# A change to a kernel

A Trainium2 kernel in raw Bass. Each change is traced through the code before it is run; then its result is given, and at the end why.

## The inputs

From the reference program:

~~~python
D_MODEL = 1024
BATCH = 1
SEQ = 512
DEPTH = 2
HEAD_DIM = 64
NSA_HEADS = 16
NSA_GROUPS = 2
NSA_HPG = NSA_HEADS // NSA_GROUPS
NSA_WIDTH = NSA_HEADS * HEAD_DIM
CMP_BLOCK = 32
CMP_STRIDE = 16
CMP_HIDDEN = 2 * HEAD_DIM
SEL_BLOCK = 64
SEL_TOPK = 8
WINDOW = 512
SEL_Q_BLOCK = 64
FOX_HEADS = 16
FOX_WIDTH = FOX_HEADS * HEAD_DIM
Q_BLOCK = 128
ROPE_THETA = 10000.0
RMS_EPS = 1e-6
NEG_INF = -1e30
FORCED_SCORE = 1e4
SPLITS = (
    NSA_WIDTH,
    3 * 2 * NSA_GROUPS * HEAD_DIM,
    3 * NSA_HEADS,
    NSA_WIDTH,
    FOX_WIDTH,
    FOX_WIDTH,
    FOX_WIDTH,
    FOX_HEADS,
    FOX_WIDTH,
    2 * D_MODEL,
)
IN_COLS = sum(SPLITS)
kernel_name = 'nsa_fox_gated_hybrid'
_drawn_inputs = setup_inputs
def setup_inputs(seed: int = 0) -> dict:
    key = jax.random.key(seed)
    ks = jax.random.split(key, 14)
    f32 = jnp.float32
    def nrm(k, shape, scale):
        return jax.random.normal(k, shape, f32) * scale
    return {
        'x': nrm(ks[0], (BATCH, SEQ, D_MODEL), 1.0),
        'norm_g': 1.0 + nrm(ks[1], (DEPTH, D_MODEL), 0.01),
        'w_in': nrm(ks[2], (DEPTH, D_MODEL, IN_COLS), D_MODEL ** -0.5),
        'b_forget': jax.random.uniform(ks[3], (DEPTH, FOX_HEADS), f32, 1.0, 5.0),
        'cmp_pe_k': nrm(ks[4], (DEPTH, CMP_BLOCK, HEAD_DIM), 0.1),
        'cmp_w1_k': nrm(ks[5], (DEPTH, CMP_BLOCK * HEAD_DIM, CMP_HIDDEN), (CMP_BLOCK * HEAD_DIM) ** -0.5),
        'cmp_w2_k': nrm(ks[6], (DEPTH, CMP_HIDDEN, HEAD_DIM), CMP_HIDDEN ** -0.5),
        'cmp_pe_v': nrm(ks[7], (DEPTH, CMP_BLOCK, HEAD_DIM), 0.1),
        'cmp_w1_v': nrm(ks[8], (DEPTH, CMP_BLOCK * HEAD_DIM, CMP_HIDDEN), (CMP_BLOCK * HEAD_DIM) ** -0.5),
        'cmp_w2_v': nrm(ks[9], (DEPTH, CMP_HIDDEN, HEAD_DIM), CMP_HIDDEN ** -0.5),
        'w_proj_nsa': nrm(ks[10], (DEPTH, NSA_WIDTH, D_MODEL), NSA_WIDTH ** -0.5),
        'w_proj_fox': nrm(ks[11], (DEPTH, FOX_WIDTH, D_MODEL), FOX_WIDTH ** -0.5),
        'w_out': nrm(ks[12], (DEPTH, D_MODEL, D_MODEL), D_MODEL ** -0.5),
        'final_g': 1.0 + nrm(ks[13], (D_MODEL,), 0.01),
    }
def setup_inputs(seed=0):
    import zlib
    import numpy as np
    out = dict(_drawn_inputs(seed))
    spreads = {}
    factors = {'norm_g': 8.0,
     'cmp_pe_k': 8.0,
     'cmp_w1_k': 2.826,
     'cmp_w2_k': 2.778,
     'cmp_pe_v': 4.951,
     'final_g': 5.485}
    for name, (base, spread) in spreads.items():
        noise = np.random.default_rng([zlib.crc32(name.encode()), seed]).standard_normal(out[name].shape)
        drawn = base * np.exp(spread * noise) if base else spread * noise
        out[name] = __import__('jax').numpy.asarray(drawn.astype(out[name].dtype))
    for name, factor in factors.items():
        out[name] = (out[name] * factor).astype(out[name].dtype)
    return out
~~~

## The kernel

This version passes the check below. Parts that the changes do not touch are left out, as marked.

~~~python
from contextlib import ExitStack
import numpy as np
import concourse.bass as bass
from concourse import mybir
F32 = mybir.dt.float32
F32R = mybir.dt.float32r
ALU = mybir.AluOpType
ACT = mybir.ActivationFunctionType
AX_X = mybir.AxisListType.X
P = 128
T = 512
D = 1024
# ... lines 13 to 15 left out
PAIRS = HEADS // 2
GROUPS = 2
KT = D // P
QT = T // P
# ... lines 20 to 30 left out
C_G = C_KV + 3 * 2 * GROUPS * HD
C_ZA = C_G + 3 * HEADS
C_QB = C_ZA + D
C_KB = C_QB + D
C_VB = C_KB + D
C_F = C_VB + D
C_ZB = C_F + HEADS
C_RA = C_ZB + D
C_RB = C_RA + D
IN_COLS = C_RB + D
KV_UNITS = [(C_KV, P), (C_KV + P, P), (C_G, 3 * HEADS), (C_F, HEADS),
            (C_KV + 2 * P, P), (C_QA, P), (C_KV + 4 * P, P), (C_KV + 3 * P, P), (C_KV + 5 * P, P), (C_ZA, P)]
U_CYCLE, U_MERGE, U_OUT, U_ALL = 10, 56, 88, 96
CYCLE_STEPS = 24
S_ALL = CYCLE_STEPS * PAIRS
A_ALL = 6 * PAIRS
SM_RING = 4
CB_PARTS = 10
C_PLACE = 2 * CJ * P + 2 * HD + GROUPS * T + 2 * CJ * GROUPS * N_PAD + 4 * GROUPS * N_PAD
GAINS, PLACES = (DEPTH + 1) * KT, 2 * DEPTH * CJ
LAG_SCALE, LAG_TURN, LAG_PT, LAG_PV = 1, 2, 3, 4
PT_COLS = 3 * 384 + T
def spread(total, busy):
    level = 0.0
    while sum(max(0.0, level - b) for b in busy) < total:
        level += 0.05
    cum, done = [], 0.0
    for b in busy:
        done += max(0.0, level - b)
# ... lines 60 to 75 stand in the diff
        self.begin, self.end = {}, []
        for u in range(6):
# ... lines 78 to 83 stand in the diff
        self.next_g = g if next_g is None else next_g
        self.plan = Plan(last)
        self.half = l * (U_ALL // 2) + U_CYCLE // 2 + 3 * i
        self.nsa, self.fox = Pair(True, l, i, g), Pair(False, l, i, g)
    def unit(self, u):
        return self.half + u // 2, u % 2
    def step(self, s):
        if s < 0:
            return None if self.first else (Pair(False, self.l, self.i - 1, self.g), 8 + s)
        if s < 16:
            return self.nsa, s
        if s < CYCLE_STEPS:
            return self.fox, s - 16
        return None if self.last else (Pair(True, self.l, self.i + 1, self.next_g), s - CYCLE_STEPS)
class Pair:
    def __init__(self, nsa, l, i, group):
        self.nsa, self.l, self.i, self.g = nsa, l, i, group
        self.steps = 16 if nsa else 8
        self.b = 0 if nsa else 1
        self.s0 = l * S_ALL + CYCLE_STEPS * i + (0 if nsa else 16)
# ... lines 104 to 109 stand in the diff
        return [(h, h, None) for h in range(2)]
def bass_trunk(nc, x, norm_g, w_in, b_forget, pe_k, w1_k, w2_k, pe_v, w1_v, w2_v, w_nsa, w_fox,
               w_out, final_g, rope_c, rope_s, out):
    ctx = ExitStack()
    with ctx:
        scope = [ctx]
        def sb(name, shape, dt=F32):
            return scope[-1].enter_context(nc.sbuf_tensor(name, shape, dt))
        def psum(name, shape):
            return ctx.enter_context(nc.psum_tensor(name, shape, F32))
        def sem(name):
            return ctx.enter_context(nc.semaphore(name))
        u_hi = sb("u_hi", [P, KT, T], F32R)
        u_lo = sb("u_lo", [P, KT, T], F32R)
        rstd = sb("rstd", [P, T])
        w_raw = sb("w_raw", [P, 2, KT, P])
        w_hi = sb("w_hi", [P, 2, KT, P], F32R)
        w_lo = sb("w_lo", [P, 2, KT, P], F32R)
        cosT = sb("cosT", [P, T])
        sinT = sb("sinT", [P, T])
        causal = sb("causal", [P, T])
        cmp_mask = sb("cmp_mask", [P, QT, 2, N_PAD])
        ident = sb("ident", [P, P])
        ones = sb("ones", [P, P])
        q_nsa = sb("q_nsa", [P, 2, T], F32R)
        q_fox = sb("q_fox", [P, 2, 2, T], F32R)
        v_raw = sb("v_raw", [P, T])
        kcb = sb("kcb", [P, GROUPS, 2 * N_PAD])
        vcb = sb("vcb", [P, GROUPS, 2, P], F32R)
# ... lines 139 to 145 left out
        row_max = sb("row_max", [P, SM_RING])
        row_sum = sb("row_sum", [P, SM_RING])
        row_inv = sb("row_inv", [P, SM_RING])
        with ExitStack() as own_place:
            scope.append(own_place)
            y_all = [sb(f"y_all{n}", [P, PAIRS, T]) for n in range(2)]
            scope.pop()
        with ExitStack() as own_place:
            scope.append(own_place)
# ... lines 155 to 157 left out
        with ExitStack() as own_place:
            scope.append(own_place)
# ... lines 160 to 171 left out
        with ExitStack() as own_place:
            scope.append(own_place)
            xT = sb("xT", [P, KT, T])
            scope.pop()
        with ExitStack() as own:
            scope.append(own)
# ... lines 178 to 182 left out
            prob = sb("prob", [P, SM_RING, T])
            kf_hi = sb("kf_hi", [P, 2, T], F32R)
            kf_lo = sb("kf_lo", [P, 2, T], F32R)
            kk_hi = sb("kk_hi", [P, 2, 2, T], F32R)
            kk_lo = sb("kk_lo", [P, 2, 2, T], F32R)
# ... lines 188 to 199 left out
        with ExitStack() as own:
            scope.append(own)
# ... lines 202 to 212 left out
        with ExitStack() as own:
            scope.append(own)
# ... lines 215 to 218 left out
            yt_lo.append(sb("yt_lo1", [P, KT, T], F32R))
            m_sum = sb("m_sum", [P, 2, T])
            scope.pop()
        with ExitStack() as own:
            scope.append(own)
# ... lines 224 to 237 left out
        scores = [psum(f"scores{n}", [P, T]) for n in range(2)]
# ... lines 239 to 241 left out
        x_banks = turned + scores
# ... lines 243 to 306 left out
        s_mm = sem("s_mm")
        s_max = sem("s_max")
# ... lines 309 to 313 left out
        pt_lo_done = sem("pt_lo_done")
# ... lines 315 to 355 left out
        kv_widths = [w for _, w in KV_UNITS]
# ... lines 357 to 362 left out
        def cycles(eng, l, body, unrolled=False):
# ... lines 364 to 373 left out
            body(Cycle(l, PAIRS - 1, 1, last=True))
        def keys(pair, stream):
            if pair.nsa:
                return kk_hi[:, pair.g, stream], kk_lo[:, pair.g, stream]
            return kf_hi[:, stream], kf_lo[:, stream]
# ... lines 379 to 384 left out
        def x_late(h):
            return o_nat[:, 2 * h:2 * h + 2, LATE:D], scores[h][:, :].rearrange("p (q c) -> p q c", q=2)
# ... lines 387 to 398 left out
        def turned_tiles(s, qt):
            bank = turned[s % 2][:, 0:P * (qt + 1)]
            return bank if qt == 0 else bank.rearrange("p (k c) -> p k c", k=qt + 1)
        block = ctx.enter_context(nc.Block())
        @block.sync
        def _(sp):
            def load(src, l, col, width, half, par, free=None):
                sp.wait_ge(w_lo_done, 2 * half + par + 1 if free is None else free)
                apart(sp)
                sp.dma_start(w_raw[:, par:par + 1, :, 0:width],
                             src[:, bass.ds(l, 1), :, bass.ds(col, width)]).then_inc(w_landed[par], 16)
# ... lines 410 to 423 left out
            for l in range(DEPTH):
# ... lines 425 to 430 left out
                for to, n in ((gf_raw[:, :, 0:3 * HEADS], 2), (gf_raw[:, :, 3 * HEADS:GF], 3)):
                    col, width = KV_UNITS[n]
                    sp.dma_start(to.unsqueeze(1), w_view[:, bass.ds(l, 1), :, bass.ds(col, width)]
# ... lines 434 to 451 left out
                half, last = base + U_CYCLE // 2 + 3 * (PAIRS - 1), P * (PAIRS - 1)
                load(w_view, l, C_QB + last, P, half, 0)
                load(w_view, l, C_KB + last, P, half, 1)
                load(w_view, l, C_VB + last, P, half + 1, 0)
                load(w_view, l, C_ZB + last, P, half + 1, 1)
# ... lines 457 to 481 left out
        def _(pool):
# ... lines 483 to 509 left out
            def rotate(l, n, src, to=q_rope):
# ... lines 511 to 516 left out
                pool.tensor_tensor(to[:, :], src[:, :], cosT[:, :], ALU.mult).then_inc(rope_parts, 1)
# ... lines 518 to 522 left out
                pool.tensor_tensor(to[:, :], to[:, :], q_swap[:, :], ALU.add).then_inc(rope_done, 1)
# ... lines 524 to 529 left out
                pool.wait_ge(cmp_dve, 4 * m + 4)
                apart(pool)
                inv = pc_inv[:, :].rearrange("p (q h) -> p q h", h=2)
                pool.tensor_tensor(inv, inv, gates[:, :, bass.ds(2 * i, 2)], ALU.mult).then_inc(cmp_pool, 1)
                pool.wait_ge(cmp_pool, 3 * m + 2)
                apart(pool)
                pool.tensor_tensor(pc[:, :, :], pc[:, :, :], pc_inv[:, :].unsqueeze(2).broadcast_to(
                    [P, 2 * QT, N_PAD]), ALU.mult).then_inc(cmp_pool, 1)
            def gate_output(pair):
                pool.wait_ge(o_read, 2 * pair.r + 3)
                apart(pool)
                pool.wait_ge(z_done, pair.r + 2)
                apart(pool)
                y = y_all[0 if pair.nsa else 1][:, bass.ds(pair.i, 1), :]
                pool.tensor_tensor(y, y, z_silu[:, pair.b:pair.b + 1, :], ALU.mult).then_inc(y_mul, 1)
            def q_sin(c):
                pool.wait_ge(swap_done, c + 1)
                apart(pool)
                pool.tensor_tensor(q_swap[:, :], q_swap[:, :], sinT[:, :], ALU.mult).then_inc(rope_parts, 1)
            def q_sum(c):
                pool.wait_ge(rope_parts, 2 * (c + 1))
                apart(pool)
                pool.tensor_tensor(q_rope[:, :], q_rope[:, :], q_swap[:, :], ALU.add).then_inc(rope_done, 1)
            def bias_of(pair):
                pool.wait_ge(s_mm, pair.s0 - 15)
                apart(pool)
                for h in range(2):
                    first = HD * (1 - h)
                    pool.dma_start(kf_lo[first:first + 2, h, :],
# ... lines 559 to 566 stand in the diff
                if branch is None:
                    ins = pool.tensor_scalar(p, p, row_inv[:, ring:ring + 1], None, ALU.mult)
                else:
                    gate = gates[:, qt, bass.ds(2 * pair.i + HEADS * branch + h, 1)]
                    ins = pool.tensor_scalar(p, p, row_inv[:, ring:ring + 1], gate, ALU.mult, ALU.mult)
                ins.then_inc(s_scaled, 1)
            def body(cycle):
                plan, l, i = cycle.plan, cycle.l, cycle.i
                todo = {}
                def at(slot, what):
                    todo.setdefault(slot, []).append(what)
                at(0, lambda: bias_of(cycle.fox))
                at(2, lambda: compressed_shift(cycle.nsa.m))
                at(4, lambda: compressed_scale(cycle.nsa.m, i))
                if not cycle.first:
                    at(LAG_PV + 2, lambda: gate_output(Pair(False, l, i - 1, cycle.g)))
                at(CYCLE_STEPS + 1 if cycle.last else 16 + LAG_PV + 2, lambda: gate_output(cycle.nsa))
                if cycle.last:
                    at(CYCLE_STEPS + LAG_PV, lambda: gate_output(cycle.fox))
                else:
                    at(plan.end[2] + 4, lambda: q_sin(l * 10 + 3 + i))
                    at(plan.end[2] + 5, lambda: q_sum(l * 10 + 3 + i))
                for s in range(max([plan.slots] + [k + 1 for k in todo])):
                    if s < plan.slots and s - LAG_SCALE < CYCLE_STEPS and cycle.step(s - LAG_SCALE):
                        scale_step(*cycle.step(s - LAG_SCALE))
                    for what in todo.get(s, []):
                        what()
            for l in range(DEPTH):
                pool.wait_ge(x_odd, X_ACT)
# ... lines 596 to 627 left out
        def _(act):
            elsewhere = [0]
            def split_hi(half, par, width=P, wait=True):
# ... lines 631 to 633 left out
                act.activation(w_hi[:, par, :, 0:width], w_raw[:, par, :, 0:width],
# ... lines 635 to 644 left out
            def root(n):
                act.wait_ge(var_done, n + 1)
                to = rstd_t if n == 0 else rstd
                act.activation(to[:, :], to[:, :], ACT.Sqrt).then_inc(std_done, 1)
            def swap_copy(c, places=range(4), c_prev=True, src=q_raw):
# ... lines 650 to 653 left out
                for n in places:
                    to = 32 * (n ^ 1)
                    ins = act.activation(q_swap[to:to + 32, :], src[32 * n:32 * n + 32, :], ACT.Copy)
# ... lines 657 to 683 left out
            def k_round(src, places, waits):
                for s, value in waits:
                    act.wait_ge(s, value)
                for h, (b, stream) in enumerate(places):
                    for rows in (own(h), other(h)):
                        ins = act.activation(kk_hi[rows, b, stream, :], src[own(h), :], ACT.Copy)
                ins.then_inc(part_hi_done, 1)
            def v_round(n, to):
                act.wait_ge(v_turned, n + 1)
                act.activation(to, misc[:, :].rearrange("p (k s d) -> p s k d", k=QT, s=2),
# ... lines 694 to 702 left out
            def body(cycle):
                plan, l, i, nsa, fox = cycle.plan, cycle.l, cycle.i, cycle.nsa, cycle.fox
                todo = {}
                def at(slot, what):
                    todo.setdefault(slot, []).append(what)
                for slot, units in plan.begin.items():
                    for u in units:
                        at(slot, lambda u=u: split_hi(*cycle.unit(u + 1)))
                qk = 2 * (l * PAIRS + i)
                if cycle.first or cycle.last:
                    at(plan.end[0] + 2, lambda: qf_round([(qk_raw_done, qk + 1), (s_mm, nsa.s0 + 1)], (0,)))
                    at(plan.end[0] + 3, lambda: qf_round([], (1,)))
                else:
                    at(plan.end[0] + 2, lambda: qf_round([(qk_raw_done, qk + 1), (s_mm, nsa.s0 + 1)]))
                if cycle.last:
                    at(plan.end[1] + 2, lambda: kf_round([(qk_raw_done, qk + 2)], (0,)))
                    at(plan.end[1] + 3, lambda: kf_round([], (1,)))
                else:
                    at(plan.end[1] + 2, lambda: kf_round([(qk_raw_done, qk + 2)]))
                c = l * 10 + 3 + i
                if not cycle.last:
                    for lag, what in ((2, lambda: swap_copy(c, (0, 1))),
                                      (3, lambda: swap_copy(c, (2, 3))),
                                      (6, lambda: q_round((0,), [(rope_done, c + 1), (s_mm, fox.s0 + 1)])),
                                      (7, lambda: q_round((1,), []))):
                        at(plan.end[2] + lag, what)
                v, z = (2, 3) if cycle.last else (3, 4)
                at(plan.end[v] + 3, lambda: v_round(l * 10 + 2 + i, v_fox[:, :, :, 0:HD]))
                at(plan.end[z] + 2, lambda: z_tanh_of(fox.r, 1))
                if not cycle.first:
# ... lines 733 to 747 stand in the diff
                def lower_half(pair, h):
                    act.wait_ge(pv_mm, pair.a0 + pair.steps // QT // 2 * (h + 1))
                    act.activation(o_low[:, h, :], o_pair[HD:2 * HD, :], ACT.Copy, scale=0.5).then_inc(o_low_done, 1)
                if not cycle.first:
                    before = Pair(False, l, i - 1, cycle.g)
                    at(0, lambda: lower_half(before, 0))
                    at(LAG_PV, lambda: lower_half(before, 1))
                at(8 + LAG_PV, lambda: lower_half(nsa, 0))
                at(16 + LAG_PV, lambda: lower_half(nsa, 1))
                if cycle.last:
                    at(CYCLE_STEPS, lambda: lower_half(fox, 0))
                    at(CYCLE_STEPS + LAG_PV, lambda: lower_half(fox, 1))
                    at(plan.end[4] + 3, lambda: gate_tanh(l, 0, 0))
                if cycle.first:
                    at(1, lambda: z_tanh_of(2 * PAIRS * l, 0))
                m = nsa.m
                def cmp_exponent():
                    act.wait_ge(cmp_pool, 3 * m + 1)
                    act.activation(pc[:, :, :], pc[:, :, :], ACT.Exp, scale=SCALE).then_inc(cmp_exp, 1)
                def cmp_copy():
                    act.wait_ge(cmp_turned, m + 1)
                    act.activation(pc_t[0:2 * N_PAD, :], misc[0:2 * N_PAD, :], ACT.Copy).then_inc(cmp_pt_hi, 1)
                at(3, cmp_exponent)
                at(6, cmp_copy)
                for s in range(max([plan.slots] + [k + 1 for k in todo])):
                    if s < CYCLE_STEPS:
                        exp_step(*cycle.step(s))
                    if s < plan.slots and s - LAG_TURN < CYCLE_STEPS and cycle.step(s - LAG_TURN):
                        hi_step(*cycle.step(s - LAG_TURN))
# ... lines 777 to 787 left out
            for k in range(0, KT, 2):
                last = k == KT - 2
                for own_k in (k, k + 1) if last else (k + 1,):
# ... lines 791 to 794 left out
                if last:
# ... lines 796 to 799 left out
                act.wait_ge(x_odd, X_ACT if last else k // 2 + 1)
# ... lines 801 to 815 left out
            for to, src in ((cosT[:, :], rope_c), (sinT[:, :], rope_s)):
                act.dma_start(to, src).then_inc(rope_landed, 16)
# ... lines 818 to 975 left out
        def _(dve):
            def split_lo(half, par, width=P):
                dve.wait_ge(w_hi_done, 2 * half + par + 1)
                dve.tensor_tensor(w_lo[:, par, :, 0:width], w_raw[:, par, :, 0:width],
                                  w_hi[:, par, :, 0:width], ALU.subtract).then_inc(w_lo_done, 1)
# ... lines 981 to 994 left out
            def variance(n):
                dve.wait_ge(sq_summed, QT - 1 + n)
                dve.wait_ge(row_squared, 2)
                to, src = (rstd_t, squared) if n == 0 else (rstd, misc)
                dve.tensor_scalar(to[:, :], src[:, :], 1.0 / D, EPS, ALU.mult, ALU.add).then_inc(var_done, 1)
            def inverse_root(n):
                dve.wait_ge(std_done, n + 1)
                to = rstd_t if n == 0 else rstd
                dve.reciprocal(to[:, :], to[:, :]).then_inc(rstd_t_done, 1)
# ... lines 1004 to 1008 left out
            def scaled(to, src):
                return dve.tensor_tensor(to, src, rstd[:, :], ALU.mult)
            def raw_of(half, par, c, waits, to=q_raw, bank=None):
# ... lines 1012 to 1014 left out
                scaled(to[:, :], acc[par][:, :] if bank is None else bank).then_inc(raw_done, 1)
            def v_of(half, par, to, waits):
# ... lines 1017 to 1019 left out
                scaled(to, acc[par][:, :]).then_inc(v_raw_done, 1)
# ... lines 1021 to 1030 left out
            def q_rest(parts, src=q_rope):
                dve.wait_ge(part_hi_done, parts + 1)
# ... lines 1033 to 1036 left out
            def qf_rest(parts):
                dve.wait_ge(part_hi_done, parts + 1)
                for h in range(2):
                    ins = dve.tensor_tensor(q_fox[other(h), h, 0, :], qk_raw[own(h), :], q_fox[own(h), h, 0, :],
                                            ALU.subtract)
                ins.then_inc(part_lo_done, 1)
            def kf_rest(parts, heads=(0, 1), m=None):
                if 1 in heads:
                    dve.wait_ge(part_hi_done, parts + 1)
# ... lines 1046 to 1052 left out
            def k_rest(src, places, parts):
                dve.wait_ge(part_hi_done, parts + 1)
                for h, (b, stream) in enumerate(places):
                    for rows in (own(h), other(h)):
                        ins = dve.tensor_tensor(kk_lo[rows, b, stream, :], src[own(h), :],
                                                kk_hi[own(h), b, stream, :], ALU.subtract)
                ins.then_inc(part_lo_done, 1)
            def v_rest(n, to, hi):
                dve.wait_ge(v_hi_done, n + 1)
                dve.tensor_tensor(to, misc[:, :].rearrange("p (k s d) -> p s k d", k=QT, s=2), hi,
                                  ALU.subtract).then_inc(v_lo_done, 1)
            def z_silu_of(r, b):
                dve.wait_ge(z_th_done, r + 1)
                dve.scalar_tensor_tensor(z_silu[:, b, :], z_th[:, :], 1.0, z_silu[:, b, :],
                                         ALU.add, ALU.mult).then_inc(z_done, 1)
            def body(cycle):
                plan, l, i, nsa, fox = cycle.plan, cycle.l, cycle.i, cycle.nsa, cycle.fox
                todo = {}
                def at(slot, what):
                    todo.setdefault(slot, []).append(what)
                for slot, units in plan.begin.items():
                    for u in units:
                        at(slot + 1, lambda u=u: split_lo(*cycle.unit(u + 1)))
                parts = l * 26 + 3 + 3 * i
                qk = 2 * (l * PAIRS + i)
                def qk_of(n):
                    half, par = cycle.unit(n)
                    dve.wait_ge(unit_mm, 2 * half + par + 1)
                    if n == 1 or not cycle.first:
                        dve.wait_ge(part_lo_done, parts + 1 if n == 1 else parts - 1)
                    scaled(qk_raw[:, :], acc[par][:, :]).then_inc(qk_raw_done, 1)
                at(plan.end[0] + 1, lambda: qk_of(0))
                at(plan.end[1] + 1, lambda: qk_of(1))
                at(plan.end[0] + (4 if cycle.first or cycle.last else 3), lambda: qf_rest(parts))
                if cycle.last:
                    at(plan.end[1] + 3, lambda: kf_rest(parts + 1, (0,), nsa.m))
                    at(plan.end[1] + 4, lambda: kf_rest(parts + 1, (1,)))
                else:
                    at(plan.end[1] + 3, lambda: kf_rest(parts + 1))
                if not cycle.last:
                    c = l * 10 + 3 + i
                    at(plan.end[2] + 1, lambda: raw_of(*cycle.unit(2), c, [(rope_done, c), (cmp_s, nsa.m + 1)]))
                    at(plan.end[2] + 2, lambda: q_cos(l * 10 + 3 + i))
                    at(plan.end[2] + 8, lambda: q_rest(parts + 2))
                v, z = (2, 3) if cycle.last else (3, 4)
                at(plan.end[v] + 4, lambda: v_rest(l * 10 + 2 + i, v_fox[:, :, :, HD:2 * HD], v_fox[:, :, :, 0:HD]))
                at(plan.end[v] + 1, lambda: v_of(*cycle.unit(v), v_raw[:, :], [(v_turned, l * 10 + 2 + i)]))
                at(plan.end[z] + 1, lambda: z_raw_of(*cycle.unit(z), fox.r, 1))
                at(plan.end[z] + 3, lambda: z_silu_of(fox.r, 1))
                if not cycle.first:
                    late = max(0, Plan().end[5] + 1 - CYCLE_STEPS)
                    at(late, lambda: z_raw_of(cycle.half - 1, 1, nsa.r, 0))
                    at(late + 2, lambda: z_silu_of(nsa.r, 0))
# ... lines 1106 to 1118 stand in the diff
                    dve.wait_ge(s_exp, pair.s0 + s + 1)
# ... lines 1120 to 1126 stand in the diff
                def head_output(pair, h):
                    dve.wait_ge(o_low_done, 2 * pair.r + h + 1)
                    y = y_all[0 if pair.nsa else 1][own(h), bass.ds(pair.i, 1), :]
                    dve.scalar_tensor_tensor(y, o_pair[0:HD, :].unsqueeze(1), 0.5, o_low[:, h:h + 1, :],
                                             ALU.mult, ALU.add).then_inc(o_read, 1)
                if not cycle.first:
                    before = Pair(False, l, i - 1, cycle.g)
                    at(1, lambda: head_output(before, 0))
                    at(LAG_PV + 1, lambda: head_output(before, 1))
                at(8 + LAG_PV + 1, lambda: head_output(nsa, 0))
                at(16 + LAG_PV + 1, lambda: head_output(nsa, 1))
                if cycle.last:
                    at(CYCLE_STEPS + 1, lambda: head_output(fox, 0))
                    at(CYCLE_STEPS + LAG_PV, lambda: head_output(fox, 1))
                m = nsa.m
                def cmp_top():
                    dve.wait_ge(cmp_s, m + 1)
                    flat = misc[:, 0:2 * QT * N_PAD].rearrange("p (a n) -> p a n", n=N_PAD)
                    mask = cmp_mask[:, :, :, :].rearrange("p q h n -> p (q h) n")
                    dve.tensor_tensor(pc[:, :, :], flat, mask, ALU.add).then_inc(cmp_dve, 1)
                    dve.wait_ge(cmp_dve, 4 * m + 1)
                    dve.tensor_reduce(pc_max[:, :], pc[:, :, :], AX_X, ALU.max).then_inc(cmp_dve, 1)
                def cmp_norm():
                    dve.wait_ge(cmp_exp, m + 1)
                    dve.tensor_reduce(pc_sum[:, :], pc[:, :, :], AX_X, ALU.add).then_inc(cmp_dve, 1)
                    dve.wait_ge(cmp_dve, 4 * m + 3)
                    dve.reciprocal(pc_inv[:, :], pc_sum[:, :]).then_inc(cmp_dve, 1)
                def cmp_rest():
                    dve.wait_ge(cmp_pt_hi, m + 1)
# ... lines 1156 to 1178 left out
                for s in range(max([plan.slots] + [k + 1 for k in todo])):
                    def step(lag):
                        now = s < plan.slots and s - lag < CYCLE_STEPS
                        return cycle.step(s - lag) if now else None
# ... lines 1183 to 1224 left out
            for l in range(DEPTH):
# ... lines 1226 to 1271 left out
                raw_of(*kv(4), l * 10, [(rope_done, l * 10)] if l else [], bank=scores[0][:, :])
# ... lines 1273 to 1293 left out
                raw_of(*kv(6), l * 10 + 2, [], to=qk_raw)
# ... lines 1295 to 1305 left out
                ck = scores[0][0:HD, 0:GROUPS * N_PAD].rearrange("d (g n) -> d g n", g=GROUPS)
# ... lines 1307 to 1435 left out
        def _(pe):
# ... lines 1437 to 1444 left out
            def unit_piece(first, last, half, par, width=P, hi=None, lo=None, each_k=None, free=None, bank=None,
                           late_lo=False, place=None):
                for n in range(first, last):
                    k, which = divmod(n, 3)
                    if late_lo:
                        k, which = divmod(n, 2) if n < 2 * KT else (n - 2 * KT, 2)
# ... lines 1451 to 1461 left out
                        (u_lo if which == 1 else u_hi)[:, k, :]
                    own_w = w[:, par, k, 0:width] if place is None else (u_lo if which == 2 else u_hi)[:, k, place]
                    ins = pe.matmul((bank or acc[par])[0:width, :], own_w, rhs,
                                    start=(n == 0), stop=(n == 23))
                    if n == 23:
                        ins.then_inc(unit_mm, 1)
            def bank_read(cycle, u):
                l, i = cycle.l, cycle.i
                r = cycle.nsa.r
                if u == 0:
                    return (v_raw_done, l * 10 + 2) if cycle.first else (z_raw_done, r + 1)
                if u == 1:
                    return z_raw_done, r + 2
                if u in (2, 3):
                    return qk_raw_done, 2 * (l * PAIRS + i) + u - 1
                if u == 4:
                    return (v_raw_done, l * 10 + 3 + i) if cycle.last else (raw_done, l * 10 + 4 + i)
                return (z_raw_done, r + 3) if cycle.last else (v_raw_done, l * 10 + 3 + i)
            def turn_v(n, src):
                pe.wait_ge(v_raw_done, n + 1)
                for kt in range(QT):
                    ins = pe.transpose(misc[:, P * kt:P * kt + P], src[:, P * kt:P * kt + P], ident[:, :])
                ins.then_inc(v_turned, 1)
            def body(cycle):
                plan, l, i, nsa, fox = cycle.plan, cycle.l, cycle.i, cycle.nsa, cycle.fox
                extra = {}
                def turn():
                    pe.wait_ge(v_lo_done, l * 10 + 2 + i)
# ... lines 1490 to 1512 stand in the diff
                    for kt in range(qt + 1):
                        ins = pe.transpose(turned[s % 2][:, P * kt:P * kt + P],
                                           prob[:, s % SM_RING, P * kt:P * kt + P], ident[:, :])
                    ins.then_inc(s_turned, 1)
                def value_step(pair, a):
# ... lines 1518 to 1524 stand in the diff
                        pe.wait_ge(cb_ready, CB_PARTS * (l + 1))
                    if a == 0:
                        pe.wait_ge(v_lo_done, l * 10 + 2 + (0 if pair.nsa else pair.i + 1))
                    for kt in range(QT):
                        q0 = P * kt
                        v = v_pair[:, pair.g, stream, kt, :] if pair.nsa else v_fox[:, stream, kt, :]
                        for m, pt in enumerate((pt_hi, pt_lo)):
                            ins = pe.matmul(o_pair[:, q0:T], v, pt[:, a % 2, 384 * kt + q0:384 * kt + T],
                                            start=first and (kt, m) == (0, 0),
                                            stop=last and (kt, m) == (QT - 1, 1))
                    ins.then_inc(pv_mm, 1)
                def cmp_scores():
                    pe.wait_ge(raw_done, l * 10 + 3 + i)
                    pe.wait_ge(cb_ready, CB_PARTS * l + 2)
                    pe.wait_ge(v_lo_done, l * 10 + 2 + i)
                    apart(pe)
                    for qt in range(QT):
                        ins = pe.matmul(misc[:, 64 * qt:64 * qt + 64], q_raw[:, P * qt:P * qt + P],
                                        kcb[:, nsa.g, :], start=True, stop=True)
                    ins.then_inc(cmp_s, 1)
                def cmp_turn():
                    pe.wait_ge(cmp_pool, 3 * nsa.m + 3)
                    apart(pe)
                    for qt in range(QT):
                        ins = pe.transpose(misc[0:2 * N_PAD, P * qt:P * qt + P],
                                           pc[:, 2 * qt:2 * qt + 2, :].rearrange("p h n -> p (h n)"), ident[:, :])
                    ins.then_inc(cmp_turned, 1)
                def cmp_values(h):
                    if h == 0:
                        pe.wait_ge(cmp_pt_lo, nsa.m + 1)
                    pe.matmul(o_pair[:, :], vcb[:, nsa.g, h, :], pc_t[:, :], start=False, stop=False)
                for slot, what in ((1, cmp_scores), (5, cmp_turn), (9, lambda: cmp_values(0)),
                                   (17, lambda: cmp_values(1))):
# ... lines 1558 to 1565 stand in the diff
                for s in range(max([plan.slots] + [k + 1 for k in extra])):
                    if s < plan.slots and s - LAG_TURN < CYCLE_STEPS and cycle.step(s - LAG_TURN):
                        turn_step(*cycle.step(s - LAG_TURN))
                    if s < CYCLE_STEPS and cycle.step(s + 1):
                        score_step(*cycle.step(s + 1))
                    want = plan.cum[s] if s < plan.slots else done
                    while done < want:
                        u = done // 24
                        stop = min(want, 24 * u + 24)
                        unit_piece(done - 24 * u, stop - 24 * u, *cycle.unit(u), free=bank_read(cycle, u))
                        done = stop
                    for what in extra.get(s, []):
                        what()
            def run_in(n):
                for _ in range(n):
                    pe.matmul(x_banks[3][:, 0:P], ones[:, :], ones[:, :], start=True, stop=True)
            pe.wait_ge(consts, 3)
            def first_upper(k):
                pe.wait_ge(w_hi_done, 1)
                pe.wait_ge(u_lo_done[k % 2], k // 2 + 1)
                pe.matmul(acc[0][:, :], w_hi[:, 0, k, :], u_hi[:, k, :], start=(k == 0), stop=False)
                pe.matmul(acc[0][:, :], w_hi[:, 0, k, :], u_lo[:, k, :], start=False, stop=False)
            def first_lower(k):
                pe.wait_ge(w_lo_done, 3)
                return pe.matmul(acc[0][:, :], w_lo[:, 0, k, :], u_hi[:, k, :], start=False, stop=(k == KT - 1))
            run_in(8)
            for k in range(KT):
                pe.wait_ge(x_landed[k // 2], 16)
                if k >= 4:
# ... lines 1595 to 1618 left out
            for l in range(DEPTH):
# ... lines 1620 to 1643 left out
                kv(4, bank=scores[0])
# ... lines 1645 to 1660 left out
                pe.matmul(scores[0][0:HD, 0:64], c_w2[:, 0, :], c_hid[:, 0, :], start=True,
# ... lines 1662 to 1699 left out
                def turn_x_late():
                    pe.wait_ge(x_back, 16 * DEPTH)
                    for qt in range(QT):
                        for p in range(2):
                            first = 2 * P * (qt % 2) + P * p
                            ins = pe.transpose(scores[qt // 2][:, first:first + P],
# ... lines 1706 to 1716 left out
            def last_piece(qt, first=0, last=24):
                cols = slice(P * qt, P * qt + P)
                for n in range(first, last):
                    k, which = divmod(n, 3)
# ... lines 1721 to 1752 left out
def kernel(**inputs):
# ... lines 1754 to 1757 left out
    for name in _INS:
        a = np.ascontiguousarray(inputs[name])
        arrays[f"in_{name}_dram"] = a
        args.append(nc.dram_tensor(f"in_{name}_dram", a.shape, mybir.dt.from_np(a.dtype), kind="ExternalInput").ap())
    for name, a in zip(("rope_cos", "rope_sin"), rope_tables()):
        arrays[f"in_{name}_dram"] = a
        args.append(nc.dram_tensor(f"in_{name}_dram", a.shape, mybir.dt.from_np(a.dtype), kind="ExternalInput").ap())
    args.append(nc.dram_tensor("out_0_dram", (1, T, D), F32, kind="ExternalOutput").ap())
# ... lines 1766 to 1768 left out
~~~

## The check

Each version is built for the chip and then run in the instruction-level simulator with its race detector on. The run must end, and the outputs must be finite and agree with the reference within bounds. A version can fail by a data race, a semaphore race, a deadlock, NaN or inf, wrong values, a read of memory that it has not written, or a refusal by the build. The simulator fills memory that was never written with NaN and refuses most reads of bytes that still belong to an earlier tile.

## Change 1, to the kernel above

~~~diff
--- before.py
+++ after.py
@@ -60,16 +60,17 @@
         cum.append(min(total, int(done)))
     cum[-1] = total
     return cum
+NSA_ORDER = [(0, 1), (0, 0), (1, 0), (0, 2), (0, 3), (1, 1), (1, 2), (1, 3)]
+SCORE_COST = {(0, 0): 1.0, (1, 0): 0.0}
 class Plan:
     def __init__(self, last=False):
         self.last = last
         self.slots = CYCLE_STEPS + (LAG_PV if last else 0)
         busy = [0.0] * self.slots
         for s in range(self.slots):
-            for lag, costs in ((-1, (1.0, 1.0, 1.5, 2.0)), (LAG_TURN, (0.5, 1.0, 1.5, 2.0)),
-                               (LAG_PV, (0.0, 0.0, 0.0, 5.6))):
-                if not last or 0 <= s - lag < CYCLE_STEPS or s - lag < 0:
-                    busy[s] += costs[(s - lag) % QT]
+            for lag, cost in ((-1, self.score_cost), (LAG_TURN, self.turn_cost), (LAG_PV, self.value_cost)):
+                if not last or s - lag < CYCLE_STEPS:
+                    busy[s] += cost((s - lag) % CYCLE_STEPS)
         for s, cost in ((1, 2.0), (5, 2.0), (9, 1.0), (17, 1.0)):
             busy[s] += cost
         self.cum = spread(24 * 6, busy)
@@ -78,6 +79,17 @@
             first = next(s for s in range(self.slots) if self.cum[s] > 24 * u)
             self.begin.setdefault(first, []).append(u)
             self.end.append(next(s for s in range(self.slots) if self.cum[s] >= 24 * u + 24))
+    @staticmethod
+    def score_cost(n):
+        if n < 2 * len(NSA_ORDER) and NSA_ORDER[n % 8][1] == 0:
+            return SCORE_COST[NSA_ORDER[n % 8]]
+        return (1.0, 1.0, 1.5, 2.0)[NSA_ORDER[n % 8][1] if n < 16 else n % QT]
+    @staticmethod
+    def turn_cost(n):
+        return (0.5, 1.0, 1.5, 2.0)[NSA_ORDER[n % 8][1] if n < 16 else n % QT]
+    @staticmethod
+    def value_cost(n):
+        return 5.6 if (n % 8 in (4, 7) if n < 16 else n % QT == QT - 1) else 0.0
 class Cycle:
     def __init__(self, l, i, g, first=False, last=False, next_g=None):
         self.l, self.i, self.g, self.first, self.last = l, i, g, first, last
@@ -104,6 +116,22 @@
         self.a0 = l * A_ALL + 6 * i + (0 if nsa else 4)
         self.r = l * (2 * PAIRS) + 2 * i + (0 if nsa else 1)
         self.m = l * PAIRS + i
+    def at(self, s):
+        if not self.nsa:
+            return divmod(s, QT)
+        a, qt = NSA_ORDER[s % 8]
+        return 2 * (s // 8) + a, qt
+    def starts(self, s):
+        return s % 8 in (0, 2) if self.nsa else s % QT == 0
+    def ends(self, s):
+        return s % 8 in (4, 7) if self.nsa else s % QT == QT - 1
+    def steps_to(self, a):
+        return 8 * (a // 2) + (8 if a % 2 else 5) if self.nsa else QT * (a + 1)
+    def score_place(self, s):
+        if not self.nsa:
+            return s % 2, 0
+        r = s % 8
+        return (7 * (s // 8) + (r if r < 2 else r - 1)) % 2, P if r == 2 else 0
     def atts(self):
         if self.nsa:
             return [(h, s, 1 + s) for h in range(2) for s in range(2)]
@@ -559,8 +587,8 @@
                                    f_dram[bass.ds(2 * pair.i + h, 1)].rearrange("h a t -> (h a) t")
                                    ).then_inc(f_landed, 16)
             def scale_step(pair, s):
-                qt, ring = s % QT, s % SM_RING
-                h, _, branch = pair.atts()[s // QT]
+                (a, qt), ring = pair.at(s), s % SM_RING
+                h, _, branch = pair.atts()[a]
                 p = prob[:, ring, 0:P * (qt + 1)]
                 pool.wait_ge(s_inv, pair.s0 + s + 1)
                 apart(pool)
@@ -733,15 +761,15 @@
                     at(max(0, Plan().end[5] + 1 - CYCLE_STEPS) + 1, lambda: z_tanh_of(nsa.r, 0))
                 def exp_step(pair, s):
                     t = pair.s0 + s
-                    ring, width = s % SM_RING, P * (s % QT + 1)
+                    ring, width = s % SM_RING, P * (pair.at(s)[1] + 1)
                     act.wait_ge(s_max, t + 1)
                     act.activation(prob[:, ring, 0:width], prob[:, ring, 0:width], ACT.Exp,
                                    bias=row_max[:, ring:ring + 1], scale=-1.0,
                                    accum_out=row_sum[:, ring:ring + 1]).then_inc(s_exp, 1)
                 def hi_step(pair, s):
-                    a, qt = divmod(s, QT)
+                    a, qt = pair.at(s)
                     act.wait_ge(s_turned, pair.s0 + s + 1)
-                    if qt == 0 and not (cycle.first and pair.nsa and a < 2):
+                    if pair.starts(s) and not (cycle.first and pair.nsa and a < 2):
                         act.wait_ge(pv_mm, pair.a0 + a - 1)
                     act.activation(pt_tiles(pt_hi, a, qt), turned_tiles(s, qt), ACT.Copy)\
                         .then_inc(pt_hi_done, 1)
@@ -1106,13 +1134,14 @@
                 if cycle.last:
                     at(plan.end[4] + 1, lambda: gate_of(*cycle.unit(4)[:1], l, 0, 0))
                 def max_step(pair, s):
-                    t, qt, ring = pair.s0 + s, s % QT, s % SM_RING
+                    t, qt, ring = pair.s0 + s, pair.at(s)[1], s % SM_RING
                     width = P * (qt + 1)
+                    bank, first = pair.score_place(s)
                     dve.wait_ge(s_mm, t + 1)
                     if not (cycle.first and pair.nsa and s < SM_RING):
                         dve.wait_ge(s_turned, t - SM_RING + 1)
                     apart(dve)
-                    dve.tensor_tensor_reduce(prob[:, ring, 0:width], scores[s % 2][:, 0:width],
+                    dve.tensor_tensor_reduce(prob[:, ring, 0:width], scores[bank][:, first:first + width],
                                              causal[:, T - width:T], -SCALE, BIG, ALU.add, ALU.min,
                                              row_max[:, ring:ring + 1]).then_inc(s_max, 1)
                 def invert_step(pair, s):
@@ -1120,7 +1149,7 @@
                     ring = s % SM_RING
                     dve.reciprocal(row_inv[:, ring:ring + 1], row_sum[:, ring:ring + 1]).then_inc(s_inv, 1)
                 def lo_step(pair, s):
-                    a, qt = divmod(s, QT)
+                    a, qt = pair.at(s)
                     dve.wait_ge(pt_hi_done, pair.s0 + s + 1)
                     dve.tensor_tensor(pt_tiles(pt_lo, a, qt), turned_tiles(s, qt), pt_tiles(pt_hi, a, qt),
                                       ALU.subtract).then_inc(pt_lo_done, 1)
@@ -1490,23 +1519,31 @@
                     turn_v(l * 10 + 2 + i, v_raw)
                 extra.setdefault(plan.end[2 if cycle.last else 3] + 2, []).append(turn)
                 def score_step(pair, s):
-                    a, qt = divmod(s, QT)
+                    a, qt = pair.at(s)
                     h, stream, branch = pair.atts()[a]
                     n, cols = key_cols(qt), slice(P * qt, P * qt + P)
-                    k_hi, k_lo = keys(pair, stream)
+                    bank, first = pair.score_place(s)
+                    if first:
+                        return
+                    both = pair.nsa and qt == 0
                     if s == 0:
                         pe.wait_ge(part_lo_done, l * 26 + 3 * pair.i + (3 if pair.nsa else 5))
                         if not pair.nsa:
                             pe.wait_ge(f_landed, 32 * (pair.m + 1))
                     if not (cycle.first and pair is nsa and s < 2):
-                        pe.wait_ge(s_max, pair.s0 + s - 1)
-                    to = scores[s % 2][:, 0:n]
+                        pe.wait_ge(s_max, pair.s0 + s - (2 if pair.nsa and s % 8 == 3 else 1))
+                    if both:
+                        to = scores[bank][:, 0:2 * P].rearrange("p (s c) -> p s c", s=2)
+                        k_hi, k_lo = kk_hi[:, pair.g, :, 0:P], kk_lo[:, pair.g, :, 0:P]
+                    else:
+                        to = scores[bank][:, 0:n]
+                        k_hi, k_lo = (k[:, 0:n] for k in keys(pair, stream))
                     q_hi = q_nsa[:, h, cols] if pair.nsa else q_fox[:, h, 0, cols]
                     q_with = q_nsa[:, h, cols] if pair.nsa else q_fox[:, h, 1, cols]
-                    pe.matmul(to, q_hi, k_hi[:, 0:n], start=True, stop=False)
-                    pe.matmul(to, q_with, k_lo[:, 0:n], start=False, stop=True).then_inc(s_mm, 1)
+                    pe.matmul(to, q_hi, k_hi, start=True, stop=False)
+                    pe.matmul(to, q_with, k_lo, start=False, stop=True).then_inc(s_mm, 2 if both else 1)
                 def turn_step(pair, s):
-                    qt = s % QT
+                    qt = pair.at(s)[1]
                     pe.wait_ge(s_scaled, pair.s0 + s + 1)
                     if not (cycle.first and pair is nsa and s < 2):
                         pe.wait_ge(pt_lo_done, pair.s0 + s - 1)
@@ -1518,7 +1555,7 @@
                     h, stream, _ = pair.atts()[a]
                     per_head = pair.steps // QT // 2
                     first, last = a % per_head == 0, a % per_head == per_head - 1
-                    pe.wait_ge(pt_lo_done, pair.s0 + QT * (a + 1))
+                    pe.wait_ge(pt_lo_done, pair.s0 + pair.steps_to(a))
                     if first:
                         pe.wait_ge(o_read, 2 * pair.r + h + 1)
                     if cycle.first and pair is nsa and a == 0:
@@ -1558,8 +1595,8 @@
                     extra.setdefault(slot, []).insert(0, what)
                 for s in range(plan.slots):
                     now = cycle.step(s - LAG_PV)
-                    if s - LAG_PV < CYCLE_STEPS and now and now[1] % QT == QT - 1:
-                        extra.setdefault(s, []).append(lambda now=now: value_step(now[0], now[1] // QT))
+                    if s - LAG_PV < CYCLE_STEPS and now and now[0].ends(now[1]):
+                        extra.setdefault(s, []).append(lambda now=now: value_step(now[0], now[0].at(now[1])[0]))
                 if cycle.first:
                     score_step(nsa, 0)
                 done = 0
~~~

### Trace

1. The hunks, in diff order.
   - `NSA_ORDER`, `SCORE_COST` and `Plan.__init__`: busy costs are now taken per step modulo 24, so `cum`, `begin` and `end` change.
   - `score_cost`, `turn_cost`, `value_cost`: new cost functions.
   - `Pair.at/starts/ends/steps_to/score_place`: step to (attention, qt), and bank plus column.
   - Pool `scale_step`, ACT `exp_step`/`hi_step`, DVE `max_step`/`lo_step`: same buffers (`prob`, `turned`, `pt_hi`, `pt_lo`) under the new mapping.
   - PE `score_step`: one matmul pair fills 2×128 columns for two steps and adds 2 to `s_mm`; a step with `first` set returns.
   - PE `turn_step`, `value_step`, value slots: the new `qt`, `steps_to` and `ends`.

2. Score banks. For r = 0..7, `score_place` gives banks 0, 1, 1 (columns 128..255), 0, 1, 0, 1, 0; for s = 8..15 it gives 1, 0, 0 (upper), 1, 0, 1, 0, 1. Fox then starts at 0 and ends at 1. Is a bank overwritten before DVE has read it? The wait is `s_max >= s0+s-1`, or s0+s-2 for s%8 == 3.
   - s=3 (bank 0, last used by step 0) waits for s0+1.
   - s=4 (bank 1, steps 1 and 2) waits for s0+3.
   - s=11 (bank 1, step 8) waits for s0+9.
   - s=12 (bank 0, steps 9 and 10) waits for s0+11.
   - Fox 0 (bank 0, step 14) waits for s0+15.
   
   Each wait covers the last reader.

3. The joint matmul. Steps 1 and 2 are (a=0, qt=0) and (a=1, qt=0), both head 0, streams 0 and 1. `kk_hi[:, pair.g, :, 0:P]` is [128, 2, 128] into a [128, 2, 128] view of one bank: 256 columns, under 512. Stream 1 lands at column 128, where `max_step` reads with `first = P`. `s_mm` goes s0+1, then s0+3; step 1 waits for s0+2 and step 2 for s0+3, so both are met by that matmul. The increment of 2 is a question: the Trainium skill's overview states that compute semaphores increment by 1. No printed line shows the builder enforcing this, so it stays a small risk.

4. P buffers. a=0 fills buffer 0 in steps 0, 1, 3, 4; a=1 fills buffer 1 in steps 2, 5, 6, 7. `steps_to` gives 5, 8, 13, 16, which covers each attention's last step. `starts` at s=2 makes ACT wait for `pv_mm >= a0`, the preceding fox a=1, issued by PE at slot 3; ACT's `hi_step(2)` stands at slot 4. Step 8 needs value a=0 (PE slot 8) at ACT slot 10; step 10 needs a=1 (slot 11) at ACT slot 12. No cycle arises here.

5. Output accumulation. NSA values now fall in slots 8, 11, 16, 19, and `cmp_values` in 9 and 17. The order start, compressed, stop holds for each head. `lower_half(nsa, 0)` at ACT slot 12 follows PE slot 11.

6. The new plan, not last. Busy for slots 0..7:
   - 0: 1 + 1.5 = 2.5
   - 1: 0 + 2 + 2 = 4
   - 2: 1.5 + 1 = 2.5
   - 3: 2 + 0.5 + 5.6 = 8.1
   - 4: 1 + 0.5 = 1.5
   - 5: 1.5 + 1.5 + 2 = 5
   - 6: 2 + 2 = 4
   - 7: 1 + 1 = 2
   
   The sum over 24 slots is 100.6, so 24L − 100.6 ≥ 144 gives L = 10.2 in steps of 0.05, above every busy value. Then cum[3] = 40.8 − 17.1 = 23.7 → 23; cum[4] → 32; cum[6] = 71.4 − 27.6 = 43.8 → 43; cum[7] = 81.6 − 29.6 = 52 (51 if rounded down). So `end[0] = 4` and `end[1] = 7`.

7. The old plan for comparison. Busy sums to 102.6 and L = 10.3. cum[3] = 41.2 − 18.1 → 23, cum[7] = 82.4 − 36.2 → 46, cum[8] → 54. So `end[0] = 4`, `end[1] = 8`. The change moves `end[1]` from 8 to 7; `end[2]` stays 12 and `end[3]` goes from 16 to 15.

8. Do the DVE tasks hung on `end` still stand in an order that their waits allow? In the first cycle:
   - `at(plan.end[1] + 1, lambda: qk_of(1))` is slot 8 (formerly 9).
   - `at(plan.end[0] + (4 if cycle.first or cycle.last else 3), lambda: qf_rest(parts))` is slot 8 (as before).
   
   Both now share slot 8, and `todo.setdefault(slot, []).append(what)` keeps call order: `qk_of(1)` is appended before `qf_rest`.

9. What `qk_of(1)` waits for: `dve.wait_ge(part_lo_done, parts + 1 if n == 1 else parts - 1)`, with `parts = l*26 + 3 + 3*i`, so 4 for l=0, i=0. Who makes it 4? The NSA start waits for `l*26 + 3*i + 3` = 3 and fox for 5, so `qf_rest` makes 4 and `kf_rest` makes 5. The stride 26 = 3 + 3·8 − 1 (no `q_rest` in the last cycle) confirms exactly 3 increments before the first cycle. Thus only `qf_rest(parts)` can raise it to 4, and that now stands behind the wait on the same DVE queue. The PSUM page calls VectorE's queue strict FIFO, so the wait cannot be overtaken.

10. Can another line lift the block? `kf_rest` (slot 10) and `q_rest` (slot 20) are later still on DVE. The DVE dispatch loop's tail is left out; Pool's printed loop runs `for what in todo.get(s, [])` in list order, and two waits in one slot depend on that same convention. No printed line reorders the tasks.

11. Other cycles. A middle cycle has `qf_rest` in slot 7 and `qk_of(1)` in 8, in order. The last cycle has busy 108.7 over 28 slots, L = 9.05, cum[4] → 26, cum[8] → 43, cum[9] → 49: `end[0] = 4`, `end[1] = 9`, so slots 8 and 10. Only the first cycle of a layer collides, and layer 0 meets it.

12. Remaining shifts. `v_of` at DVE 16, `turn` at PE 17, `v_round` at ACT 18 and `v_rest` at DVE 19 keep their spacing. Unit 2 begins at slot 7 rather than 8, just where unit 1 ends, so the split of unit 3 keeps its relation to it.

13. Weighing. The score banks, P buffers and accumulation hold. The finding is certain on every schedule: in the first cycle DVE is expected to stop at slot 8 on `part_lo_done >= 4`, whose only producer follows it in the same queue; PE, ACT and Pool then starve. A refusal over the increment of 2 would come earlier but has no printed line behind it. The forecast is a deadlock.

Verdict before the run: it deadlocks (chance of passing: 6 in 100).

### Result

The version deadlocked.

~~~text
DeadlockException: Deadlock detected!
simulate(): machine quiescent with 18 timeline(s) still parked — deadlock:
  core 0 I-102: parked on SemWait { wait: SyncWait { sync_type: semaphore, id: 124, ant_name: Some("w_lo_done"), wait_mode: sem_ge_reg, wait_value: None, wait_reg: Some("SP_tmp_99") }, receive_overhead_ns: 0 }
  core 0 I-2429: parked on SemWait { wait: SyncWait { sync_type: semaphore, id: 170, ant_name: Some("s_max"), wait_mode: sem_ge_imm, wait_value: Some(10), wait_reg: None }, receive_overhead_ns: 8 }
  core 0 I-5269: parked on SemWait { wait: SyncWait { sync_type: semaphore, id: 144, ant_name: Some("part_lo_done"), wait_mode: sem_ge_imm, wait_value: Some(4), wait_reg: None }, receive_overhead_ns: 7 }
[cut]
~~~

## Trying a fix

Steps 8 to 10 found this fault. The third line is DVE in `qk_of(1)`, waiting for `part_lo_done` 4, which the later `qf_rest` must supply. `s_max` 10 fits ACT's `exp_step` for step 9; the register wait on `w_lo_done` is SP's. The message is cut. Appending `qf_rest` first restores the order.

~~~diff
--- before.py
+++ after.py
@@ -1111,6 +1111,6 @@
                     scaled(qk_raw[:, :], acc[par][:, :]).then_inc(qk_raw_done, 1)
                 at(plan.end[0] + 1, lambda: qk_of(0))
+                at(plan.end[0] + (4 if cycle.first or cycle.last else 3), lambda: qf_rest(parts))
                 at(plan.end[1] + 1, lambda: qk_of(1))
-                at(plan.end[0] + (4 if cycle.first or cycle.last else 3), lambda: qf_rest(parts))
                 if cycle.last:
                     at(plan.end[1] + 3, lambda: kf_rest(parts + 1, (0,), nsa.m))
~~~

In slot 8 of a first cycle `qf_rest` now reads `qk_raw` and raises `part_lo_done` to 4 before `qk_of(1)` waits and overwrites it. Its ACT work stands in slot 7, and unit 1 ends in PE slot 7. Middle and last cycles keep their order, since their slots differ. No count or space changes. The remaining risks are the `s_mm` increment of 2 and shifted tasks in left-out lines; the printed waits support both, so a pass is likely. Chance of passing: 85 in 100.

The patched version passed the check.

The pass confirms that placing `qf_rest` ahead of `qk_of(1)` cures the hang and that, in this check, no second fault stood behind it; the patched version was not run on a chip. The swap adds no wait, keeps the new step order whole and gives up no overlap that the first cycle could have had, since `qk_of(1)` needs the count that `qf_rest` raises. One detail of the try needs correction: in a first cycle the ACT work behind `qf_rest` stands in slots 6 and 7, at `plan.end[0] + 2` and `+ 3`, and only its second half stands in slot 7.

## Why change 1 failed

The deciding rule is that a wait must not stand ahead of its only producer in one engine's queue. `todo` keeps the order of the `at` calls within a slot, and by the Trainium skill's PSUM page VectorE's queue is strict FIFO, so a chip would hang too (not run). Before the change only the slot numbers protected these lines: `end[1] = 8` put `qk_of(1)` in slot 9, after `qf_rest`, although it was registered first.

The trace in hindsight. The forecast was right, by the real cause. Steps 6 to 9 decided it, with the recount of L = 10.2 and `end[1] = 7`, and they hold. Step 10 rested on the left-out end of the VectorE loop; the parked wait and the pass after a mere swap of two `at` calls agree with its assumption of list order. Step 3's doubt over the `s_mm` increment of 2 is settled for the check: the build took it, and the patched version keeps it. The bank and buffer findings of steps 2 to 5 also fit that pass.

To carry over. When a change alters the cost table behind computed slots, recompute the slots and check each engine's resulting order: a task that supplies a count which only it can supply must come before the task of the same engine that waits for that count. The slot numbers decide this between slots, and for tasks in `todo` the order of registration decides it within one slot.
